# A change to a kernel

A Trainium2 kernel in raw Bass. Each change is traced through the code before it is run; then its result is given, and at the end why.

## The inputs

From the reference program:

~~~python
D_MODEL = 1024
BATCH = 1
SEQ = 1024
DEPTH = 1
CHUNK = 64
RNN_WIDTH = 1024
RNN_HEADS = 8
RNN_HEAD_DIM = RNN_WIDTH // RNN_HEADS
CONV_WIDTH = 4
LRU_C = 8.0
SGU_WIDTH = 1024
SGU_GROUPS = 8
SGU_GROUP_DIM = SGU_WIDTH // SGU_GROUPS
SGU_BLOCK = 2 * CHUNK
D_FF = 3 * D_MODEL
FFN_CONV_WIDTH = 3
N_BRANCHES = 2
N_MOD = 6
EPS = 1e-6
IN_COLS = 2 * RNN_WIDTH + 2 * SGU_WIDTH + N_BRANCHES * D_MODEL
kernel_name = "hybrid_rglru_sgu_convffn_block"
_drawn_inputs = setup_inputs
def setup_inputs(seed: int = 0) -> dict:
    key = jax.random.key(seed)
    ks = jax.random.split(key, 26)
    def nrm(k, shape, scale):
        return jax.random.normal(k, shape, jnp.float32) * scale
    a_c = jax.random.uniform(ks[12], (DEPTH, RNN_WIDTH), jnp.float32, 0.9, 0.999)
    s = a_c ** (1.0 / LRU_C)
    lru_lambda = jnp.log(s) - jnp.log1p(-s)
    return {
        "x": nrm(ks[0], (BATCH, SEQ, D_MODEL), 1.0),
        "c": nrm(ks[1], (BATCH, D_MODEL), 1.0),
        "w_ada": nrm(ks[2], (DEPTH, D_MODEL, N_MOD * D_MODEL), D_MODEL ** -0.5),
        "b_ada": nrm(ks[3], (DEPTH, N_MOD * D_MODEL), 0.02),
        "norm_mix_g": 1.0 + nrm(ks[4], (DEPTH, D_MODEL), 0.05),
        "w_in": nrm(ks[5], (DEPTH, D_MODEL, IN_COLS), D_MODEL ** -0.5),
        "rnn_conv_w": nrm(ks[6], (DEPTH, CONV_WIDTH, RNN_WIDTH), CONV_WIDTH ** -0.5),
        "rnn_conv_b": nrm(ks[7], (DEPTH, RNN_WIDTH), 0.02),
        "lru_w_a": nrm(ks[8], (DEPTH, RNN_HEADS, RNN_HEAD_DIM, RNN_HEAD_DIM), RNN_HEAD_DIM ** -0.5),
        "lru_b_a": nrm(ks[9], (DEPTH, RNN_WIDTH), 0.02),
        "lru_w_x": nrm(ks[10], (DEPTH, RNN_HEADS, RNN_HEAD_DIM, RNN_HEAD_DIM), RNN_HEAD_DIM ** -0.5),
        "lru_b_x": nrm(ks[11], (DEPTH, RNN_WIDTH), 0.02),
        "lru_lambda": lru_lambda,
        "sgu_ln_g": 1.0 + nrm(ks[13], (DEPTH, SGU_WIDTH), 0.05),
        "sgu_ln_b": nrm(ks[14], (DEPTH, SGU_WIDTH), 0.02),
        "sgu_w_s": nrm(ks[15], (DEPTH, SGU_GROUPS, SGU_BLOCK, SGU_BLOCK), SGU_BLOCK ** -0.5),
        "sgu_b_s": 1.0 + nrm(ks[16], (DEPTH, SGU_GROUPS, SGU_BLOCK), 0.1),
        "w_branch_a": nrm(ks[17], (DEPTH, RNN_WIDTH, D_MODEL), RNN_WIDTH ** -0.5),
        "w_branch_b": nrm(ks[18], (DEPTH, SGU_WIDTH, D_MODEL), SGU_WIDTH ** -0.5),
        "w_out": nrm(ks[19], (DEPTH, D_MODEL, D_MODEL), D_MODEL ** -0.5),
        "norm_ffn_g": 1.0 + nrm(ks[20], (DEPTH, D_MODEL), 0.05),
        "w_up": nrm(ks[21], (DEPTH, D_MODEL, 2 * D_FF), D_MODEL ** -0.5),
        "ffn_conv_w": nrm(ks[22], (DEPTH, FFN_CONV_WIDTH, 2 * D_FF), FFN_CONV_WIDTH ** -0.5),
        "ffn_conv_b": nrm(ks[23], (DEPTH, 2 * D_FF), 0.02),
        "w_down": nrm(ks[24], (DEPTH, D_FF, D_MODEL), D_FF ** -0.5),
        "norm_final_g": 1.0 + nrm(ks[25], (D_MODEL,), 0.05),
    }
def setup_inputs(seed=0):
    import zlib
    import numpy as np
    out = dict(_drawn_inputs(seed))
    spreads = {}
    factors = {'lru_b_a': 38.301,
     'lru_b_x': 8.0,
     'sgu_ln_g': 6.996,
     'sgu_ln_b': 28.588,
     'ffn_conv_b': 6.072,
     'rnn_conv_b': 3.577,
     'sgu_b_s': 3.564,
     'norm_ffn_g': 2.725}
    for name, (base, spread) in spreads.items():
        noise = np.random.default_rng([zlib.crc32(name.encode()), seed]).standard_normal(out[name].shape)
        drawn = base * np.exp(spread * noise) if base else spread * noise
        out[name] = __import__('jax').numpy.asarray(drawn.astype(out[name].dtype))
    for name, factor in factors.items():
        out[name] = (out[name] * factor).astype(out[name].dtype)
    return out
~~~

## The kernel

This version passes the check below. Parts that the changes do not touch are left out, as marked.

~~~python
from contextlib import ExitStack
import concourse.bass as bass
from concourse import mybir
F32 = mybir.dt.float32
F32R = mybir.dt.float32r
ALU = mybir.AluOpType
ACT = mybir.ActivationFunctionType
AX = mybir.AxisListType.X
P = 128
HALF = 512
EPS = 1e-6
LRU_C = 8.0
def build(nc, a, out):
    _, S, D = a["x"].shape
    KT = D // P
# ... lines 16 to 31 left out
    for t, rows in enumerate(ROWS):
# ... lines 33 to 54 left out
    with ExitStack() as ctx:
        def sem(name):
            return ctx.enter_context(nc.semaphore(name))
        BASE = (nc.sbuf_base + 31) // 32 * 32
        KB = 1024
        TILE = 4 * S
        OFF = {}
        at = BASE
        for name, size in (("H", 8 * 2 * TILE), ("Y", 8 * 2 * TILE), ("X", 8 * TILE),
                           ("WRAW", 2 * TILE), ("WSP", 4 * TILE), ("T", 4 * TILE), ("BD", 3 * KB),
                           ("C", 4 * KB + 512)):
# ... lines 66 to 69 left out
        def place(name, shape, dt, region, offset=0):
            return nc.alloc_sbuf_tensor_at(name, [P] + shape, dt, offset=OFF[region] + offset)
        QUAD = 8 * HALF * 4
        KH = KT // 2
        HALF_OP = KH * P * 4
        def quad(name, region, offset):
            return place(name, [2, KH, HALF], F32R, region, offset)
        yq = place("yq", [4, 2, KH, HALF], F32R, "Y")
# ... lines 78 to 80 left out
        t1w, t2w = (place(n, [KH, HALF], F32, "H", i * QUAD + QUAD // 2) for i, n in enumerate(("t1w", "t2w")))
        hq = place("hq", [4, 2, KH, HALF], F32R, "MY")
# ... lines 83 to 85 left out
        v1w, v2w, v3w = (place(n, [KH, HALF], F32, "MH", i * QUAD + QUAD // 2) for i, n in enumerate(("v1w", "v2w", "v3w")))
        raw = [place(f"raw{i}", [KH, P], F32, r, o) for i, (r, o) in enumerate(
            [("WRAW", i * HALF_OP) for i in range(4)] + [("T", 0), ("T", HALF_OP)])]
        wop = [place(f"wop{i}", [2, KH, P], F32R, "WSP", 2 * i * HALF_OP) for i in range(4)]
        snap_p1 = place("snap_p1", [HALF], F32, "T", 3 * TILE)
        snap_p5 = place("snap_p5", [HALF], F32, "T", 3 * TILE + 4 * HALF)
        snap_u2 = place("snap_u2", [HALF], F32, "BD")
        snap_u2r = place("snap_u2r", [HALF], F32, "T", 2 * TILE)
        xtok = place("xtok", [NB, D], F32, "Y")
        ada_w = [place(f"ada_w{i}", [KT, HALF], F32, r, o * QUAD) for i, (r, o) in enumerate(
            [("H", 0), ("Y", 3), ("H", 1), ("Y", 2)])]
        x0T = place("x0T", [KT, S], F32, "H", 2 * QUAD)
        tn = place("tn", [KT, S], F32, "X")
# ... lines 99 to 105 stand in the diff
        xc_split = place("xc_split", [2, S], F32R, "X")
        xc = [place(f"xc{i}", [S], F32, "X", (3 - i) * TILE) for i in range(2)]
        gg = [place(f"gg{i}", [S], F32, "X", (4 + i) * TILE) for i in range(2)]
        th, m2 = (place(n, [S], F32, "X", (6 + i) * TILE) for i, n in enumerate(("th", "m2")))
        la_a = place("la_a", [S], F32, "H", 3 * QUAD)
        ti = [place(f"ti{i}", [S], F32, "H", 3 * QUAD + (1 + i) * TILE) for i in range(2)]
# ... lines 112 to 114 left out
        tg = [place(f"tg{i}", [S], F32, "T", (1 + i) * TILE) for i in range(2)]
        ws_raw = place("ws_raw", [G, P], F32, "T", 1 * TILE)
        sbias = place("sbias", [G, P], F32, "H", 3 * QUAD + TILE)
        vhat = place("vhat", [G, P], F32, "H", 3 * QUAD + 2 * TILE)
        wsT = place("wsT", [G, P], F32, "H", 3 * QUAD + 3 * TILE)
        YA_AT = {"b11": ("H", 3), "b22": ("Y", 0), "t1": ("H", 0), "t2": ("H", 1), "t3": ("H", 2), "b21": ("Y", 2), "t4": ("Y", 1)}
        ya_quad = {part: quad(f"ya_{part}", r, o * QUAD) for part, (r, o) in YA_AT.items()}
        ya_raw = {part: place(f"ya_raw_{part}", [KH, HALF], F32, r, o * QUAD + QUAD // 2) for part, (r, o) in YA_AT.items()}
        ya_pair = [place("ya_pair0", [2, S], F32, "T", TILE), place("ya_pair1", [3, S], F32, "H", 3 * QUAD)[:, 0:3:2, :]]
        ma = place("ma", [KH, S], F32, "Y", 3 * QUAD)
        yb_split = [place(f"yb_split{k}", [2, S], F32R, "H", ((3 + k // 2) % 4) * QUAD + k % 2 * 2 * TILE) for k in range(KT)]
        merged_split = place("merged_split", [KT, 2, S], F32R, "MH")
        xT = place("xT", [KT, S], F32, "X")
        mt = place("mt", [S], F32, "T", 3 * TILE)
        to1q, to2q, to3q, to4q = (quad(f"to{i + 1}q", "MY", at * QUAD) for i, at in enumerate((3, 0, 1, 2)))
        to2_last = place("to2_last", [HALF], F32, "T", 3 * TILE)
        snap_o1, snap_o5 = (place(n, [HALF], F32, "T", TILE + i * 4 * HALF) for i, n in enumerate(("snap_o1", "snap_o5")))
        sq_o = place("sq_o", [S], F32, "T", 2 * TILE)
        ada_ring = [place(f"ada_ring{i}", [D], F32, "Y", QUAD + at * TILE) for i, at in enumerate((0, 1, 3))]
        ada_acc = place("ada_acc", [D], F32, "Y", QUAD + 2 * TILE)
        QC = 2 * P
        quarter_ring = [place(f"quarter_ring{i}", [QC], F32, "H", 3 * QUAD + i * 4 * QC) for i in range(4)]
        quarter_acc = place("quarter_acc", [QC], F32, "BD", 2 * KB)
        n22, n12 = (place(n, [KH, HALF], F32, "MH", (i + 1) * QUAD) for i, n in enumerate(("n22", "n12")))
        HID_AT = [("MH", 3 * QUAD), ("MH", 3 * QUAD + QUAD // 2), ("T", TILE), ("MH", 0)]
        hid = [place(f"hid{i}", [2, S], F32R, r, o) for i, (r, o) in enumerate(HID_AT)]
        hidw = [place(f"hidw{i}", [2, S], F32, r, o) for i, (r, o) in enumerate(HID_AT)]
        part_b = [place(f"part_b{i}", [2, HALF], F32R, r, o) for i, (r, o) in enumerate(HID_AT)]
        part_t = [place(f"part_t{i}", [2, HALF], F32R, r, o) for i, (r, o) in enumerate(HID_AT)]
        raw_t = [place(f"raw_t{i}", [2, HALF], F32, r, o) for i, (r, o) in enumerate(HID_AT)]
        part_3 = [place(f"part_3{i}", [2, HALF], F32R, r, o + TILE) for i, (r, o) in enumerate(HID_AT)]
        DK = 2
        D_SIZE = 2 * DK * HALF * 4
# ... lines 148 to 150 left out
        dq = [place(f"dq{i}", [2, DK, HALF], F32, r, o * D_SIZE) for i, (r, o) in enumerate(D_AT)]
        q = place("q", [S], F32, "T", 3 * TILE)
        sq = place("sq", [S], F32, "MY", 3 * QUAD)
        diag = place("diag", [NB, P], F32, "MY", 3 * QUAD + TILE)
        n11_rows, n21 = place("n11_rows", [KH, S], F32, "MH", 3 * QUAD), place("n21", [KH, HALF], F32, "T", TILE)
        n11 = n11_rows[:, :, 0:HALF]
        qf = place("qf", [S], F32, "MH", QUAD)
        sqf = [place(f"sqf{i}", [HALF], F32, "MH", QUAD + TILE + i * 4 * HALF) for i in range(4)]
        fin = place("fin", [KT, S], F32, "MY")
        otok = place("otok", [NB, D], F32, "MY", 8 * TILE)
        coff = [0]
        def const(name, shape, dt=F32):
# ... lines 163 to 165 left out
            t = place(name, shape, dt, "C", coff[0])
# ... lines 167 to 169 left out
        ident = const("ident", [P])
        ones = const("ones", [P])
        mod = const("mod", [6 * KT])
# ... lines 173 to 175 left out
        cact = const("cact", [KT])
        hba = const("hba", [KT])
        hbx = const("hbx", [KT])
        la4 = const("la4", [KT])
        la4n = const("la4n", [KT])
        lt = const("lt", [6, KT])
# ... lines 182 to 189 left out
        dsh = const("dsh", [KH])
        assert coff[0] <= 4 * KB + 512, coff[0]
        def C(name, i=0, n=1):
            c0 = col[name] + i
# ... lines 194 to 202 stand in the diff
            return t[:, :, :].rearrange("p h (b t) -> p (h b) t", t=P)
        consts_made, eps_made, param_T, param_col = sem("consts_made"), sem("eps_made"), sem("param_T"), sem("param_col")
        x_landed = [sem(f"x_landed{i}") for i in range(4)]
        rows_landed = [sem(f"rows_landed{i}") for i in range(2)]
        ada_landed = [[sem(f"ada_landed{p}_{i}") for i in range(2)] for p in range(4)]
# ... lines 208 to 215 stand in the diff
        raw_land = [sem(f"raw_land{i}") for i in range(6)]
        s_made, snapped, joined = sem("s_made"), sem("snapped"), sem("joined")
        bd_landed, bd_hi, bd_lo, bd_done = (sem(x) for x in ("bd_landed", "bd_hi", "bd_lo", "bd_done"))
        tap0, conv_done, xc_hi, xc_lo = (sem(x) for x in ("tap0", "conv_done", "xc_hi", "xc_lo"))
        gelu_done, gates_read, ach, th_ready, w1_ready = (sem(x) for x in ("gelu_done", "gates_read", "scalar_step", "th_ready", "w1_ready"))
        m2_ready, msq_ready, tail_step, scanned, y_ready = (sem(x) for x in ("m2_ready", "msq_ready", "tail_step", "scanned", "y_ready"))
        ya_spilled = [sem(f"ya_spilled{i}") for i in range(2)]
        tg_ready, tg_spilled, tg_back = sem("tg_ready"), [sem(f"tg_spilled{i}") for i in range(2)], [sem(f"tg_back{i}") for i in range(2)]
        zv_ready, ws_landed, ws_masked, ws_psum, ws_ready = (sem(x) for x in ("zv_ready", "ws_landed", "ws_masked", "ws_psum", "ws_ready"))
        r_psum, sbias_ready = sem("r_psum"), sem("sbias_ready")
        v_psum, var_ready, sd_ready, vhat_ready, mix_psum, mixed_ready, zu_ready, yb_ready = (
            sem(x) for x in ("v_psum", "var_ready", "sd_ready", "vhat_ready", "mix_psum", "mixed_ready",
                             "zu_ready", "yb_ready"))
        kept_back, ya_hi, ya_lo = [sem(f"kept_back{i}") for i in range(2)], sem("ya_hi"), sem("ya_lo")
        yb_hi, yb_lo, ma_done, mb_done, mg_hi, mg_lo = (
            sem(x) for x in ("yb_hi", "yb_lo", "ma_done", "mb_done", "mg_hi", "mg_lo"))
        ring_landed, ring_used = [sem(f"ring_landed{s}") for s in range(4)], sem("ring_used")
        ada_sum, ada_psum, mod_ready = (
            sem(x) for x in ("ada_sum", "ada_psum", "mod_ready"))
        x2_ready, sq2_ready, q2_added = (sem(x) for x in ("x2_ready", "sq2_ready", "q2_added"))
        x2_half, sq2_half, q2_half = sem("x2_half"), sem("sq2_half"), sem("q2_half")
        half_done = sem("half_done")
        ss_ready, ss_root, diag_ready, rbc_ready, nt_ready = (
            sem(x) for x in ("ss_ready", "ss_root", "diag_ready", "rbc_ready", "nt_ready"))
        dsh_ready, t_made = sem("dsh_ready"), sem("t_made")
        tap0ab, taps_done = sem("tap0ab"), sem("taps_done")
        ga_ready, g_ready, hid_hi, hid_lo = (sem(x) for x in ("ga_ready", "g_ready", "hid_hi", "hid_lo"))
        part_raw, part_hi, part_lo = sem("part_raw"), sem("part_hi"), sem("part_lo")
        part_out = [sem(f"part_{n}_out") for n in ("b", "t", "3")]
        block_landed = [sem(f"block_landed{i}") for i in range(7)]
        tile_done, down_used, fin_ready, sqf_ready, qf_added = (
            sem(x) for x in ("tile_done", "down_used", "fin_ready", "sqf_ready", "qf_added"))
        o_psum, o_act, o_dve, stored = (sem(x) for x in ("o_psum", "o_act", "o_dve", "stored"))
        H = [slice(h * HALF, (h + 1) * HALF) for h in range(2)]
# ... lines 250 to 345 left out
        def prev_unit(pos, kind, back=1):
# ... lines 347 to 376 left out
        def _(sp):
            def cols(w, c):
                return w[:, :, c:c + P]
            def load_rows(t):
                for name, n in ROWS[t]:
                    c0 = col[name] - t * P
                    sp.dma_start(prow[c0:c0 + n, t, :], row_src[name]).then_inc(rows_landed[min(t, 1)], 16)
            def load_x(i):
                sp.dma_start(xtok[:, 2 * i:2 * i + 2, :], x_tok[:, 2 * i:2 * i + 2, :]).then_inc(x_landed[i], 16)
            def load_modulation(p):
                c0 = (D if p in SCALE_PARTS else 0) + p // 2 * HALF
                for i, k in enumerate((slice(0, KH), slice(KH, KT))):
                    sp.dma_start(ada_w[p][:, k, :], w_ada[:, k, c0:c0 + HALF]).then_inc(ada_landed[p][i], 16)
            def weights(pos, start=0, stop=4):
                kind, u = item = SEQ[pos]
                for name, slot, freed_by in loads[item][start:stop]:
# ... lines 393 to 402 left out
                    else:
                        row, half = int(name[1]) - 1, int(name[2]) - 1
                        w, c0 = {"R": (w_in, row * D + u * P), "ZU": (w_in, 2 * D + (2 * u + row) * P),
# ... lines 406 to 611 left out
        @block.gpsimd
        def _(pool):
            nc.gpsimd.memset(ident[:, :], 0.0).then_inc(consts_made, 1)
            pool.wait_ge(consts_made, 1)
# ... lines 616 to 621 stand in the diff
                a11, a21, a22, a12, s1 = (raw[at[x][0]][:, 0:depth[n0], :] for x in ("A11", "A21", "A22", "A12", "S1"))
                if 0 in parts:
                    if at["S1"][1] is not None:
                        pool.wait_ge(f_lo, at["S1"][1] + 1)
# ... lines 626 to 664 left out
        def _(pe):
            PRODUCTS = ((0, 0), (0, 1), (1, 0))
            def token_sums(psum, h, q=q):
                for j in range(HB):
                    last = nc.tensor.matmul(psum[:, j:j + 1], q[:, h * HALF + j * P:h * HALF + (j + 1) * P],
                                            ones[:, 0:1], start=True, stop=True)
                last.then_inc(ss_ready, 1)
            def norm_scale(h):
                pe.wait_ge(diag_ready, h + 1)
                nc.tensor.matmul(ps[3][:, h, :], ones[:, :],
# ... lines 675 to 679 left out
            def param_columns(t):
                n = sum(n for _, n in ROWS[t])
                return nc.tensor.transpose(ps[0][:, min(t, 1), t * P:t * P + n], prow[0:n, t, :], ident[0:n, 0:n])
            for i in range(NB):
# ... lines 684 to 687 left out
                for m in range(KT):
                    last = nc.tensor.transpose(blocks(ps[XSLOT[i % 3]])[:, m, :], xtok[:, i, m * P:(m + 1) * P], ident[:, :])
                last.then_inc(xT_psum, 1)
# ... lines 691 to 694 left out
            for t in range(1, len(ROWS)):
                last = param_columns(t)
            last.then_inc(param_T, 1)
            pe.wait_ge(cact_ready, 1)
            def column_sums(acc, n, psum):
# ... lines 700 to 744 stand in the diff
                if pos < 2:
                    return
                pe.wait_ge(*outputs_read(pos - 2, tile))
                now = pos - 1
# ... lines 749 to 759 left out
            def three(bank, left, lk, right, rk, first, last, onto=False):
                for w, x in PRODUCTS:
                    done = nc.tensor.matmul(bank, left[:, w, lk, :], right[:, x, rk, :],
                                            start=(first and w == 0 and x == 0), stop=(last and w == 1),
                                            skip_group_check=onto)
                return done
            def product7(bank, n, right, onto=False, row_ready=None):
                ready(n)
                for k in range(depth[n]):
                    if row_ready is not None and k in row_ready:
                        pe.wait_ge(*row_ready[k])
# ... lines 771 to 836 left out
            def normed(k, x, h):
                return BLOCKS[k // KH][h][:, x, k % KH, :]
            FIRST = BANKS[0] + BANKS[1]
            def first_gates():
# ... lines 841 to 870 left out
                pe.wait_ge(s1_ready, 2)
                part_columns(3)
                pe.wait_ge(shift_ready, 2)
# ... lines 874 to 879 left out
            def block_diag(m, banks):
# ... lines 881 to 883 left out
                for j in range(2):
                    for w, x in PRODUCTS:
                        for h in range(2):
                            last = nc.tensor.matmul(banks[j][:, h, :], bd_split[:, w, j, :], xc_split[:, x, H[h]],
                                                    start=(w == 0 and x == 0), stop=(w == 1))
                    last.then_inc(bd_done, 1)
            def between(pos, w):
# ... lines 891 to 894 left out
                if SEQ[pos] == ("ZV", 1) and w == 2:
                    pe.wait_ge(*outputs_read(pos - 1, 0))
                    pe.wait_ge(ws_masked, 1)
                    for g in range(G):
                        last = nc.tensor.transpose(blocks(past[0])[:, g, :], ws_raw[:, g, :], ident[:, :])
                    last.then_inc(ws_psum, 1)
                if SEQ[pos] == ("ZV", 2) and w == 2:
                    pe.wait_ge(*outputs_read(pos - 1, 0))
                    pe.wait_ge(ws_ready, 1)
                    for h in range(2):
                        last = nc.tensor.matmul(past[0][:, h, :], ones[:, :],
                                                wsT[:, 4 * h:4 * h + 4, :].rearrange("p g t -> p (g t)"), start=True, stop=True)
                    last.then_inc(r_psum, 1)
                if pos - 1 in QUARTER_AT:
                    j = QUARTER_AT[pos - 1]
                    if w == 2:
                        pe.wait_ge(*outputs_read(pos - 1, 1))
                        pe.wait_ge(*quarter_used(j, KT - 1))
                        column_sums(quarter_acc, QC // P, past[1][:, 0, 0:QC // P]).then_inc(ada_psum, 1)
                    if w == 4:
                        pe.wait_ge(mod_ready, j + 1)
                if pos in V_BLOCK:
                    b = V_BLOCK[pos]
                    if w == 1:
# ... lines 919 to 921 left out
                        for g in range(G):
                            last = nc.tensor.transpose(blocks(past[0])[:, g, :], vv[:, g, b * P:(b + 1) * P], ident[:, :])
                        last.then_inc(v_psum, 1)
                    if w == 4:
# ... lines 926 to 928 left out
                        for g in range(G):
                            last = nc.tensor.matmul(blocks(past[1])[:, g, :], vhat[:, g, :], wsT[:, g, :], start=True, stop=True)
                        last.then_inc(mix_psum, 1)
# ... lines 932 to 934 left out
            def branch_free(pos):
                def free(s):
                    set_free(pos, s)
                    if s == 1 and pos in SUMS_AT:
# ... lines 939 to 941 left out
                        column_sums(ada_acc, KT, BANKS[(pos - 1) % 2][0][:, 0, 0:KT]).then_inc(ada_psum, 1)
# ... lines 943 to 976 left out
            def proj_unit(pos):
                act_t, val_t = BANKS[pos % 2]
                i, n0, snaps = SEQ[pos][1], first_op[SEQ[pos]], 3 * block_unit[SEQ[pos]]
                rows = [None] * 7
                if i == 0:
                    rows = [{0: (mg_lo, KT - 3), KH - 1: (mg_lo, KT - 1)}]
# ... lines 983 to 1110 left out
            def out_block(i):
# ... lines 1112 to 1122 left out
                for m in range(KT):
                    if i % HB == 0:
                        pe.wait_ge(fin_ready, KT * (i // HB) + m + 1)
                    last = nc.tensor.transpose(blocks(psum)[:, m, :], fin[:, m, i * P:(i + 1) * P], ident[:, :])
                last.then_inc(o_psum, 1)
# ... lines 1128 to 1145 left out
        def _(act):
            epsc = eps_t[:, 0:1]
            def hi(n):
                slot, landed, count = slot_of[n]
                act.wait_ge(landed, count)
                if n >= 4:
                    act.wait_ge(*used_at[n - 4])
                nc.scalar.activation(wop[n % 4][:, 0, 0:depth[n], :], raw[slot][:, 0:depth[n], :], ACT.Copy).then_inc(f_hi, 1)
            def snap(pos, i):
# ... lines 1155 to 1166 left out
                nc.scalar.activation(dst[:, :], src, ACT.Copy).then_inc(snapped, 1)
            def param_copy(t):
                n = sum(n for _, n in ROWS[t])
                nc.scalar.activation(pc[:, t * P:t * P + n], ps[0][:, min(t, 1), t * P:t * P + n], ACT.Copy)\
                    .then_inc(param_col, 1)
            for c in range(4):
# ... lines 1173 to 1178 left out
                for i in (2 * c, 2 * c + 1):
                    if COPIER[i] == 0:
                        act.wait_ge(xT_psum, i + 1)
                        nc.scalar.activation(x0T[:, :, i * P:(i + 1) * P], blocks(ps[XSLOT[i % 3]]), ACT.Copy)\
                            .then_inc(xT_copied[0], 1)
                if c == 1:
# ... lines 1185 to 1187 left out
                    nc.scalar.activation(cact[:, :], C("c", 0, KT), ACT.Tanh, scale=0.5).then_inc(silu_t, 1)
                    act.wait_ge(lam_e, 1)
                    nc.scalar.activation(lt[:, 1, :], lt[:, 0, :], ACT.Exp, scale=-1.0).then_inc(lam_e, 1)
                    act.wait_ge(eps_made, 1)
                    nc.scalar.activation(sd[:, :], epsc, ACT.Sqrt)
            act.wait_ge(x_squared, NB)
            nc.scalar.activation(rs[:, :], ss[:, :], ACT.Sqrt, bias=epsc, scale=1.0 / D).then_inc(x_root, 1)
# ... lines 1195 to 1205 stand in the diff
                                     tn[:, k, :].rearrange("p (h t) -> p h t", t=HALF), ACT.Identity,
                                     bias=mod[:, k:k + 1]).then_inc(norm_hi, 1)
            u_of = ((t1q, t1w[:, :, :], 1), (t2q, t2w[:, :, :], 2), (t3q, tn[:, 0:KH, H[1]], 4), (t4q, tn[:, KH:KT, H[0]], 3))
            def u_high(i):
# ... lines 1210 to 1216 left out
                if i in (0, 3):
                    nc.scalar.activation(dst[:, 0, :, :], src, ACT.Copy).then_inc(sum_hi, 1)
                else:
                    for k in range(KH):
                        bias = mod[:, KH + k:KH + k + 1] if i == 1 else dsh1[:, k:k + 1]
# ... lines 1222 to 1235 stand in the diff
            act.wait_ge(shift_ready, 2)
            norm_high(KH)
            hi(7)
            norm_high(KH + 1)
            norm_high(KT - 2)
            norm_high(KT - 1)
# ... lines 1242 to 1265 left out
            def conv_start(pos):
# ... lines 1267 to 1272 left out
                nc.scalar.activation(xc[m % 2][:, :], flat(BANKS[pos % 2][0]), ACT.Identity, bias=C("rnn_conv_b", m),
                                     scale=C("rnn_conv_w", (CW - 1) * KT + m)).then_inc(tap0, 1)
# ... lines 1275 to 1280 left out
            def block_diag_high(m):
# ... lines 1282 to 1284 left out
                nc.scalar.activation(bd_split[:, 0, :, :], bd_raw[:, :, :], ACT.Copy).then_inc(bd_hi, 1)
            def conv_high(m):
# ... lines 1287 to 1289 left out
                nc.scalar.activation(xc_split[:, 0, :], xc[m % 2][:, :], ACT.Copy).then_inc(xc_hi, 1)
            def gate_pair(m, banks):
                if m == 0:
                    act.wait_ge(lru_consts, 4)
# ... lines 1294 to 1303 left out
            def decay(m, weights, n):
# ... lines 1305 to 1307 left out
                nc.scalar.activation(th[:, :], la_a[:, :], ACT.Tanh, bias=la4n[:, m:m + 1],
                                     scale=la4n[:, m:m + 1]).then_inc(ach, 1)
                act.wait_ge(ach, 2 * m + 1)
                nc.scalar.activation(la_a[:, :], la_a[:, :], ACT.Exp, bias=la4[:, m:m + 1],
                                     scale=la4[:, m:m + 1]).then_inc(ach, 1)
# ... lines 1313 to 1342 left out
            def ya_high(part):
                act.wait_ge(block_landed[BLOCK_ORDER.index(part)], 16)
                nc.scalar.activation(ya_quad[part][:, 0, :, :], ya_raw[part][:, :, :], ACT.Copy).then_inc(ya_hi, 1)
            def yb_high(k):
                act.wait_ge(yb_ready, k + 1)
                act.wait_ge(*used_at[first_op["A", 3] + (0, 1, 2, 4)[k // 2]])
                nc.scalar.activation(yb_split[k][:, 0, :], vv[:, k, :], ACT.Copy).then_inc(yb_hi, 1)
# ... lines 1350 to 1358 left out
            for pos in range(2, AT["B", 0]):
# ... lines 1360 to 1363 left out
                for w in range(7):
# ... lines 1365 to 1382 left out
                    if w == 3:
                        if pos == 2:
                            gate_tanh(1, 1)
                        if SEQ[pos] == ("ZV", 1):
                            act.wait_ge(ws_psum, 1)
                            nc.scalar.activation(wsT[:, :, :], blocks(BANKS[(pos - 1) % 2][0]), ACT.Copy).then_inc(ws_ready, 1)
# ... lines 1389 to 1408 left out
            def merged_high(t):
# ... lines 1410 to 1414 left out
                nc.scalar.activation(merged_split[:, row_of(t), 0, :], xT[:, row_of(t), :], ACT.Copy).then_inc(mg_hi, 1)
# ... lines 1416 to 1428 left out
            def to_high(part):
# ... lines 1430 to 1435 left out
                nc.scalar.activation(dst[:, 0], src, ACT.Copy).then_inc(sum_hi, 1)
# ... lines 1437 to 1494 left out
            def norm_high(n):
                h, k = divmod(n, KT)
                act.wait_ge(nt_ready, n + 1)
                scaled, piece = ((n11, n21), (n12, n22))[h][k // KH][:, k % KH, :], ((h11, h21), (h12, h22))[h][k // KH]
                nc.scalar.activation(piece[:, 0, k % KH, :], scaled, ACT.Identity,
                                     bias=mod[:, 3 * KT + k:3 * KT + k + 1]).then_inc(norm_hi, 1)
# ... lines 1501 to 1516 left out
            def tap(u, s, pos):
# ... lines 1518 to 1529 left out
                nc.scalar.activation(hidw[slot][:, 1 - s, :], flat(BANKS[pos % 2][s]), ACT.Identity, bias=C("ffn_conv_b", f),
                                     scale=C("ffn_conv_w2", f)).then_inc(tap0ab, 1)
# ... lines 1532 to 1535 left out
            def hid_high(u):
                slot = hid_slot(u)
                act.wait_ge(g_ready, u + 1)
                nc.scalar.activation(hid[slot][:, 0, :], hidw[slot][:, 1, :], ACT.Copy).then_inc(hid_hi, 1)
            def part_high(j, part):
# ... lines 1541 to 1564 left out
                nc.scalar.activation(dst[:, 0, :], src, ACT.Copy).then_inc(part_hi, 1)
            def t_high(i):
# ... lines 1567 to 1572 left out
                nc.scalar.activation(dst[:, 0, :, :], src[:, :, :], ACT.Copy).then_inc(sum_hi, 1)
# ... lines 1574 to 1644 left out
            def finish(i):
# ... lines 1646 to 1650 left out
                nc.scalar.activation(fin[:, m, H[h]], xT[:, m, H[h]], ACT.Identity, scale=C("norm_final_g", m))\
# ... lines 1652 to 1672 left out
        def _(dve):
            V = nc.vector
            steps = [0]
            def step_number(ins):
                steps[0] += 1
                ins.then_inc(vch, 1)
                return steps[0]
            def step(ins):
                dve.wait_ge(vch, step_number(ins))
            def lo(n):
                dve.wait_ge(f_hi, n + 1)
                kd = depth[n]
                V.tensor_tensor(wop[n % 4][:, 1, 0:kd, :], raw[slot_of[n][0]][:, 0:kd, :], wop[n % 4][:, 0, 0:kd, :].bitcast(F32),
                                ALU.subtract).then_inc(f_lo, 1)
# ... lines 1687 to 1695 left out
                dve.wait_ge(*used_at[left])
                dve.wait_ge(snapped, base + taken)
                V.tensor_tensor(out_b, in_b, kept[:, :], ALU.add).then_inc(joined, 1)
            def modulation(dst, part, g, k0=0, k1=KT):
# ... lines 1700 to 1706 stand in the diff
                    dve.wait_ge(xT_psum, i + 1)
                    V.tensor_copy(x0T[:, :, i * P:(i + 1) * P], blocks(ps[XSLOT[i % 3]])).then_inc(xT_copied[1], 1)
                if i == 3:
                    dve.wait_ge(silu_t, 1)
                    step(V.tensor_scalar(cact[:, :], cact[:, :], 1.0, 0.5, ALU.add, ALU.mult))
                    V.tensor_tensor(cact[:, :], cact[:, :], C("c", 0, KT), ALU.mult).then_inc(cact_ready, 1)
                    step(V.tensor_scalar(lt[:, 2, :], lam, -1.0, None, ALU.mult))
                    V.tensor_tensor(lt[:, 0, :], lt[:, 2, :], lam, ALU.max).then_inc(lam_e, 1)
# ... lines 1715 to 1736 stand in the diff
                    dve.wait_ge(ada_landed[p][k // KH], 16)
                    if k == mine[0]:
                        ins = V.tensor_scalar(acc[:, :], ada_w[p][:, k, :], cact[:, k:k + 1], None, ALU.mult)
                    else:
                        ins = V.scalar_tensor_tensor(acc[:, :], ada_w[p][:, k, :], cact[:, k:k + 1], acc[:, :], ALU.mult, ALU.add)
                    if k == mine[-1]:
                        ins.then_inc(acc_ready, 1)
                    else:
                        step(ins)
# ... lines 1746 to 1764 stand in the diff
                    for e in range(2):
                        dve.wait_ge(xT_copied[e], COPIER.count(e))
                V.scalar_tensor_tensor(tn[:, k, :], x0T[:, k, :], s1[:, k:k + 1], rbc0[:, :], ALU.mult, ALU.mult).then_inc(tn_ready, 1)
            def norm_low(k):
                dve.wait_ge(norm_hi, k + 1)
                low = yq[:, 0:4:3, :, k, :] if k < KH else yq[:, 1:3, :, k - KH, :]
                V.scalar_tensor_tensor(low[:, :, 1, :], tn[:, k, :].rearrange("p (h t) -> p h t", t=HALF), mod[:, k:k + 1],
                                       low[:, :, 0, :].bitcast(F32), ALU.add, ALU.subtract).then_inc(norm_lo, 1)
# ... lines 1773 to 1775 left out
            def u_low(i):
# ... lines 1777 to 1783 left out
                else:
                    for k in range(KH):
                        bias = mod[:, KH + k:KH + k + 1] if i == 1 else dsh1[:, k:k + 1]
                        dve.wait_ge(sum_hi, (KH + 1) * (i - 1) + k + 2)
# ... lines 1788 to 1815 stand in the diff
            dve.wait_ge(shift_ready, 2)
            V.tensor_tensor(dsh1[:, :], mod[:, KH:KT], mod[:, 0:KH], ALU.subtract).then_inc(dsh_ready, 1)
            lo(6)
# ... lines 1819 to 1825 stand in the diff
            norm_low(6)
            norm_low(7)
            u_sum(t1w[:, :, :], tn[:, 0:KH, H[1]], tn[:, 0:KH, H[0]])
            dve.wait_ge(u_made, 1)
            u_sum(t2w[:, :, :], tn[:, KH:KT, H[1]], t1w[:, :, :])
            u_low(0)
# ... lines 1832 to 1838 stand in the diff
            lo(10)
            u_sum(tn[:, 0:KH, H[1]], tn[:, KH:KT, H[1]], tn[:, 0:KH, H[1]])
            def conv(m, banks, weights, n):
                x, src = xc[m % 2], flat(banks[0])
                dve.wait_ge(tap0, m + 1)
                for d in range(1, CW):
# ... lines 1845 to 1847 left out
                    tap = V.scalar_tensor_tensor(x[:, d:S], src[:, 0:S - d], C("rnn_conv_w", (CW - 1 - d) * KT + m), x[:, d:S],
                                                 ALU.mult, ALU.add)
                    if d < CW - 2:
                        step(tap)
# ... lines 1852 to 1878 left out
            def quarter_piece(j, k):
# ... lines 1880 to 1882 left out
                if k == 0:
                    V.tensor_scalar(w[:, :], w[:, :], cact[:, 0:1], None, ALU.mult).then_inc(ring_used, 1)
                else:
# ... lines 1886 to 1889 left out
                    V.scalar_tensor_tensor(dst[:, :], w[:, :], cact[:, k:k + 1], before[:, :], ALU.mult, ALU.add)\
                     .then_inc(ring_used, 1)
            def quarter_columns(j, bank):
                n, c0 = QC // P, 2 * KT + QC // P * j
                dve.wait_ge(ada_psum, j + 1)
                V.tensor_tensor(mod[:, c0:c0 + n], bank[:, 0, 0:n], C("b_ada", c0, n), ALU.add).then_inc(mod_ready, 1)
# ... lines 1896 to 1910 left out
            def mix_bias(bank):
                dve.wait_ge(r_psum, 1)
                dve.wait_ge(ws_landed, 32)
                for g in range(G):
                    last = V.scalar_tensor_tensor(sbias[:, g, :], blocks(bank)[:, g, :], C("sgu_ln_b", g), sbias[:, g, :],
                                                  ALU.mult, ALU.add)
                last.then_inc(sbias_ready, 1)
# ... lines 1918 to 1960 left out
            for pos in range(2, AT["B", 0]):
# ... lines 1962 to 1966 left out
                for w in range(7):
# ... lines 1968 to 2022 left out
                        if w == 6:
                            gate_a(5)
                            yb_low(7)
                    if item == ("A", 0) and w == 5:
# ... lines 2027 to 2035 stand in the diff
            def ada_piece(e, k):
                slot, landed = ring_place(e, k)
                acc, w, used_before = ada_acc, ada_ring[slot], EARLY + KT * (e - 2) + k
                dve.wait_ge(ring_landed[slot], landed)
                if k == 0:
                    if e > 2:
                        dve.wait_ge(ada_psum, QUARTERS + e - 2)
                    V.tensor_scalar(acc[:, :], w[:, :], cact[:, 0:1], None, ALU.mult).then_inc(ring_used, 1)
                else:
                    dve.wait_ge(ring_used, used_before)
                    V.scalar_tensor_tensor(acc[:, :], w[:, :], cact[:, k:k + 1], acc[:, :], ALU.mult, ALU.add)\
# ... lines 2047 to 2050 left out
            def mod_part(e, bank):
                dve.wait_ge(ada_psum, QUARTERS + e - 1)
                V.tensor_tensor(mod[:, (e + 2) * KT:(e + 3) * KT], bank[:, 0, 0:KT], C("b_ada", (e + 2) * KT, KT), ALU.add)\
                 .then_inc(mod_ready, 1)
            def gate_b(t):
# ... lines 2056 to 2060 left out
                step(V.scalar_tensor_tensor(mt[:, :], tg[t % 2][:, :], 1.0, flat(BANKS[AT["B", t // 2] % 2][t % 2]),
# ... lines 2062 to 2248 left out
            V.tensor_tensor(dsh[:, :], mod[:, 3 * KT + KH:4 * KT], mod[:, 3 * KT:3 * KT + KH], ALU.subtract).then_inc(dsh_ready, 1)
# ... lines 2250 to 2533 left out
~~~

## The check

Each version is built for the chip and then run in the instruction-level simulator with its race detector on. The run must end, and the outputs must be finite and agree with the reference within bounds. A version can fail by a data race, a semaphore race, a deadlock, NaN or inf, wrong values, a read of memory that it has not written, or a refusal by the build. The simulator fills memory that was never written with NaN and refuses most reads of bytes that still belong to an earlier tile. The race detector takes semaphore waits and drains, with what follows from them, as order. Queue order serves between TensorE's matmuls and transposes, except in the row-tile case below; on another engine it does not order a compute instruction's write after an earlier compute instruction's read, whatever the distance. It also counts as data races, when nothing orders them, two engines on one PSUM bank and 32-partition quadrant, reads included; two matmuls from different row tiles of one tiling mode into one bank and quadrant; and two Pool instructions in which different Q7 cores both read or both write the same 16 partitions, the cores being counted from each operand's start partition. A wait on an engine's compute instruction covers its earlier compute instructions. Most reads of SBUF or PSUM bytes last written under another tensor's name are refused, padding included.

## Change 1, to the kernel above

~~~diff
--- before.py
+++ after.py
@@ -99,7 +99,6 @@
         sq0 = place("sq0", [S], F32, "T", 1 * TILE)
         prow = place("prow", [4, P], F32, "T", 2 * TILE)
         diag0 = place("diag0", [NB, P], F32, "T", 3 * TILE)
-        mod_row = place("mod_row", [HALF], F32, "T", 2 * TILE + 4 * HALF)
         rbc0 = place("rbc0", [S], F32, "T", 1 * TILE)
         part_acc = [place(f"part_acc{i}", [HALF], F32, r, o + i % 2 * 4 * HALF) for i, (r, o) in enumerate(
             [("WSP", 3 * TILE), ("WSP", 3 * TILE), ("T", 3 * TILE), ("T", 3 * TILE)])]
@@ -194,9 +193,10 @@
             return pc[:, c0:c0 + n]
         XSLOT = (1, 2, 3)
         SCALE_PARTS = (0, 2)
-        PE_ROWS = ((0, 1, 2, 4), (3, 4, 5), (), ())
+        PE_ROWS = ((0, 1, 2, 4), (2, 3, 4, 5, 6), (), ())
         COPIER = (1, 1, 0, 1, 1, 1, 1, 1)
         ps = [ctx.enter_context(nc.psum_tensor(f"ps{i}", [P, 2, HALF], F32)) for i in range(4)]
+        COLUMNS = [(ps[2][:, 0, :] if p == 1 else ps[3][:, 1, :])[:, KH * p:KH * p + KH] for p in range(4)]
         def flat(t):
             return t[:, :, :].rearrange("p h t -> p (h t)")
         def blocks(t):
@@ -208,8 +208,9 @@
         xT_psum, xT_copied = sem("xT_psum"), [sem("xT_copied_act"), sem("xT_copied_dve")]
         x_squared, x_root, x_diag, x_rbc = sem("x_squared"), sem("x_root"), sem("x_diag"), sem("x_rbc")
         vch, silu_t, cact_ready, lam_e, lru_consts = (sem(x) for x in ("vector_step", "silu_t", "cact_ready", "lam_e", "lru_consts"))
-        rbc_kept, acc_ready, row_sum, row_ready, cols_ready, s1_ready, shift_ready = (
-            sem(x) for x in ("rbc_kept", "acc_ready", "row_sum", "row_ready", "cols_ready", "s1_ready", "shift_ready"))
+        rbc_kept, acc_ready, cols_ready, s1_ready, shift_ready = (
+            sem(x) for x in ("rbc_kept", "acc_ready", "cols_ready", "s1_ready", "shift_ready"))
+        log_root, log_step = sem("log_root"), sem("log_step")
         tn_ready, norm_hi, norm_lo, spilled = sem("tn_ready"), sem("norm_hi"), sem("norm_lo"), sem("spilled")
         u_made, sum_hi, sum_lo = sem("u_made"), sem("sum_hi"), sem("sum_lo")
         f_hi, f_lo, used = sem("f_hi"), sem("f_lo"), sem("used")
@@ -616,6 +617,26 @@
             nc.gpsimd.affine_select(out=ident[:, :], in_=ident[:, :], compare_op=ALU.not_equal, fill=1.0, base=0,
                                     pattern=[[-1, P]], channel_multiplier=1).then_inc(consts_made, 1)
             nc.gpsimd.memset(ones[:, :], 1.0).then_inc(consts_made, 1)
+            lam, TERMS, logs = C("lru_lambda", 0, KT), 9, [0]
+            def log_next(ins):
+                logs[0] += 1
+                ins.then_inc(log_step, 1)
+                pool.wait_ge(log_step, logs[0])
+            pool.wait_ge(log_root, 1)
+            log_next(nc.gpsimd.tensor_tensor(lt[:, 1, :], lt[:, 1, :], lt[:, 2, :], ALU.mult))
+            log_next(nc.gpsimd.tensor_tensor(lt[:, 2, :], lt[:, 1, :], lt[:, 1, :], ALU.mult))
+            log_next(nc.gpsimd.tensor_scalar(lt[:, 3, :], lt[:, 2, :], 1.0 / (2 * TERMS + 1), 1.0 / (2 * TERMS - 1), ALU.mult, ALU.add))
+            for j in range(TERMS - 2, -1, -1):
+                log_next(nc.gpsimd.tensor_tensor(lt[:, 3, :], lt[:, 3, :], lt[:, 2, :], ALU.mult))
+                log_next(nc.gpsimd.tensor_scalar(lt[:, 3, :], lt[:, 3, :], 1.0 / (2 * j + 1), None, ALU.add))
+            log_next(nc.gpsimd.tensor_tensor(lt[:, 3, :], lt[:, 3, :], lt[:, 1, :], ALU.mult))
+            log_next(nc.gpsimd.tensor_scalar(lt[:, 3, :], lt[:, 3, :], -2.0, None, ALU.mult))
+            log_next(nc.gpsimd.tensor_scalar(lt[:, 4, :], lam, 0.0, None, ALU.min))
+            log_next(nc.gpsimd.tensor_tensor(lt[:, 4, :], lt[:, 3, :], lt[:, 4, :], ALU.add))
+            nc.gpsimd.tensor_scalar(la4[:, :], lt[:, 4, :], LRU_C / 2, None, ALU.mult).then_inc(lru_consts, 1)
+            nc.gpsimd.tensor_scalar(la4n[:, :], lt[:, 4, :], -LRU_C / 2, None, ALU.mult).then_inc(lru_consts, 1)
+            nc.gpsimd.tensor_scalar(hba[:, :], C("lru_b_a", 0, KT), 0.5, None, ALU.mult).then_inc(lru_consts, 1)
+            nc.gpsimd.tensor_scalar(hbx[:, :], C("lru_b_x", 0, KT), 0.5, None, ALU.mult).then_inc(lru_consts, 1)
             def weight_sums(item, parts=(0, 1)):
                 n0, at = first_op[item], s_slots[item]
                 made = 4 * block_unit[item]
@@ -700,45 +721,36 @@
                 for j in range(n):
                     last = nc.tensor.matmul(psum[:, j:j + 1], acc[:, j * P:(j + 1) * P], ones[:, 0:1], start=True, stop=True)
                 return last
-            ROW_IN = (ps[3], ps[2])
-            COLS = ps[3][:, 1, :]
             def keep_busy(n, tile):
                 for _ in range(n):
-                    nc.tensor.matmul(COLS, ident[:, :], tile, start=True, stop=True)
-            def modulation_rows(p, rows):
+                    nc.tensor.matmul(ps[3][:, 1, :], ident[:, :], tile, start=True, stop=True)
+            def piece_columns(p, rows):
                 for k in rows:
                     pe.wait_ge(ada_landed[p][k // KH], 16)
-                    nc.tensor.matmul(ROW_IN[p][0:1, 0, :], cact[:, k:k + 1], ada_w[p][:, k, :],
-                                     start=(k == PE_ROWS[p][0]), stop=False)
-            def add_row(p):
-                pe.wait_ge(acc_ready, p + 1)
-                nc.tensor.matmul(ROW_IN[p][0:1, 0, :], ones[:, 0:1], part_acc[p][:, :], start=False, stop=True).then_inc(row_sum, 1)
-            def row_to_columns(p):
-                pe.wait_ge(row_ready, p + 1)
-                for j in range(KH):
-                    last = nc.tensor.matmul(COLS[:, KH * p + j:KH * p + j + 1], mod_row[0:1, j * P:(j + 1) * P], ones[0:1, 0:1],
-                                            start=True, stop=True)
-                last.then_inc(cols_ready, 1)
+                    for j in range(KH):
+                        nc.tensor.matmul(COLUMNS[p][:, j:j + 1], ada_w[p][:, k, j * P:(j + 1) * P], cact[:, k:k + 1],
+                                         start=(k == PE_ROWS[p][0] and j == 0), stop=False, skip_group_check=True)
             def part_columns(p):
                 pe.wait_ge(acc_ready, p + 1)
-                column_sums(part_acc[p], KH, COLS[:, KH * p:KH * p + KH]).then_inc(cols_ready, 1)
+                for j in range(KH):
+                    last = nc.tensor.matmul(COLUMNS[p][:, j:j + 1], part_acc[p][:, j * P:(j + 1) * P], ones[:, 0:1],
+                                            start=not PE_ROWS[p], stop=True, skip_group_check=True)
+                last.then_inc(cols_ready, 1)
             pe.wait_ge(xT_copied[1], COPIER[:6].count(1))
             keep_busy(1, xtok[:, 0, 0:HALF])
-            modulation_rows(0, PE_ROWS[0])
+            piece_columns(0, PE_ROWS[0][:3])
             pe.wait_ge(x_diag, 1)
             for h in range(2):
                 norm = nc.tensor.matmul(ps[1][:, h, :], ones[:, :],
                                         diag0[:, HB * h:HB * h + HB, :].rearrange("p b t -> p (b t)"),
                                         start=True, stop=True)
             norm.then_inc(x_rbc, 1)
-            add_row(0)
-            modulation_rows(1, PE_ROWS[1][:1])
+            piece_columns(0, PE_ROWS[0][3:])
+            part_columns(0)
             pe.wait_ge(param_col, len(ROWS))
-            row_to_columns(0)
-            modulation_rows(1, PE_ROWS[1][1:])
-            add_row(1)
+            piece_columns(1, PE_ROWS[1])
+            part_columns(1)
             pe.wait_ge(s1_ready, 1)
-            row_to_columns(1)
             pe.wait_ge(shift_ready, 1)
             keep_busy(1, ada_w[0][:, 0, :])
             def set_free(pos, tile):
@@ -1195,11 +1207,6 @@
             act.wait_ge(param_T, 2)
             for t in range(1, len(ROWS)):
                 param_copy(t)
-            def row_copy(p):
-                act.wait_ge(row_sum, p + 1)
-                if p:
-                    act.wait_ge(cols_ready, p)
-                nc.scalar.activation(mod_row[0:1, :], (ps[3], ps[2])[p][0:1, 0, :], ACT.Copy).then_inc(row_ready, 1)
             def norm_high(k):
                 act.wait_ge(tn_ready, k + 1)
                 nc.scalar.activation(yq[:, 0:4:3, 0, k, :] if k < KH else yq[:, 1:3, 0, k - KH, :],
@@ -1222,14 +1229,10 @@
                         nc.scalar.activation(dst[:, 0, k, :], src[:, k, :], ACT.Identity, bias=bias).then_inc(sum_hi, 1)
             act.wait_ge(x_rbc, 1)
             nc.scalar.activation(rbc0[:, :], flat(ps[1]), ACT.Copy).then_inc(rbc_kept, 1)
-            row_copy(0)
-            hi(0)
-            row_copy(1)
-            hi(1)
+            for n in range(3):
+                hi(n)
             act.wait_ge(shift_ready, 1)
-            norm_high(0)
-            hi(2)
-            for k in range(1, KH):
+            for k in range(KH):
                 norm_high(k)
             for n in range(3, 7):
                 hi(n)
@@ -1700,7 +1703,6 @@
                 return V.scalar_tensor_tensor(dst[:, k0:k1], mod[:, part * KT + k0:part * KT + k1], 1.0, C(g, k0, k1 - k0),
                                               ALU.add, ALU.mult)
             lam = C("lru_lambda", 0, KT)
-            TERMS = 9
             V.memset(eps_t[:, :], EPS).then_inc(eps_made, 1)
             for i in range(NB):
                 if COPIER[i] == 1:
@@ -1715,22 +1717,7 @@
             def log_start():
                 dve.wait_ge(lam_e, 2)
                 step(V.tensor_scalar(lt[:, 2, :], lt[:, 1, :], 2.0, None, ALU.add))
-                step(V.reciprocal(lt[:, 2, :], lt[:, 2, :]))
-                step(V.tensor_tensor(lt[:, 1, :], lt[:, 1, :], lt[:, 2, :], ALU.mult))
-                step(V.tensor_tensor(lt[:, 2, :], lt[:, 1, :], lt[:, 1, :], ALU.mult))
-                step(V.tensor_scalar(lt[:, 3, :], lt[:, 2, :], 1.0 / (2 * TERMS + 1), 1.0 / (2 * TERMS - 1), ALU.mult, ALU.add))
-            def log_terms(*terms):
-                for j in terms:
-                    step(V.tensor_tensor(lt[:, 3, :], lt[:, 3, :], lt[:, 2, :], ALU.mult))
-                    step(V.tensor_scalar(lt[:, 3, :], lt[:, 3, :], 1.0 / (2 * j + 1), None, ALU.add))
-            def log_end():
-                step(V.tensor_tensor(lt[:, 3, :], lt[:, 3, :], lt[:, 1, :], ALU.mult))
-                step(V.tensor_scalar(lt[:, 4, :], lam, 0.0, None, ALU.min))
-                step(V.scalar_tensor_tensor(lt[:, 4, :], lt[:, 3, :], -2.0, lt[:, 4, :], ALU.mult, ALU.add))
-                V.tensor_scalar(la4[:, :], lt[:, 4, :], LRU_C / 2, None, ALU.mult).then_inc(lru_consts, 1)
-                V.tensor_scalar(la4n[:, :], lt[:, 4, :], -LRU_C / 2, None, ALU.mult).then_inc(lru_consts, 1)
-                V.tensor_scalar(hba[:, :], C("lru_b_a", 0, KT), 0.5, None, ALU.mult).then_inc(lru_consts, 1)
-                V.tensor_scalar(hbx[:, :], C("lru_b_x", 0, KT), 0.5, None, ALU.mult).then_inc(lru_consts, 1)
+                V.reciprocal(lt[:, 2, :], lt[:, 2, :]).then_inc(log_root, 1)
             def mod_pieces(p, ks):
                 acc, mine = part_acc[p], [k for k in range(KT) if k not in PE_ROWS[p]]
                 for k in ks:
@@ -1746,19 +1733,20 @@
             def mod_columns(p):
                 dve.wait_ge(cols_ready, p + 1)
                 c0 = (KT if p in SCALE_PARTS else 0) + p // 2 * KH
-                return V.tensor_tensor(mod[:, c0:c0 + KH], ps[3][:, 1, KH * p:KH * p + KH], C("b_ada", c0, KH), ALU.add)
+                return V.tensor_tensor(mod[:, c0:c0 + KH], COLUMNS[p], C("b_ada", c0, KH), ALU.add)
             def scale_columns(p):
                 step(mod_columns(p))
                 ins = modulation(s1, 1, "norm_mix_g", p // 2 * KH, p // 2 * KH + KH)
                 ins.then_inc(s1_ready, 1)
                 dve.wait_ge(s1_ready, p // 2 + 1)
             dve.wait_ge(cact_ready, 1)
+            mod_pieces(0, (3,))
             log_start()
             dve.wait_ge(x_root, 1)
             step(V.reciprocal(rs[:, :], rs[:, :]))
             V.tensor_tensor(diag0[:, :, :], ident[:, :].unsqueeze(1).to_broadcast([P, NB, P]),
                             rs[:, :].unsqueeze(2).to_broadcast([P, NB, P]), ALU.mult).then_inc(x_diag, 1)
-            mod_pieces(0, (3, 5, 6, 7))
+            mod_pieces(0, (5, 6, 7))
             def normed(k):
                 if k == 0:
                     dve.wait_ge(rbc_kept, 1)
@@ -1788,28 +1776,26 @@
                         last = V.scalar_tensor_tensor(dst[:, 1, k, :], src[:, k, :], bias, dst[:, 0, k, :].bitcast(F32),
                                                       ALU.add, ALU.subtract)
                     last.then_inc(sum_lo, 1)
-            mod_pieces(1, (0, 1, 2))
-            log_terms(7, 6)
+            mod_pieces(1, (0, 1))
             scale_columns(0)
-            mod_pieces(1, (6, 7))
             normed(0)
+            normed(1)
+            mod_pieces(1, (7,))
+            normed(2)
             lo(0)
-            normed(1)
             mod_columns(1).then_inc(shift_ready, 1)
             lo(1)
-            normed(2)
+            normed(3)
             norm_low(0)
             lo(2)
-            norm_low(1)
-            normed(3)
-            norm_low(2)
-            norm_low(3)
-            lo(3)
+            for k in range(1, KH):
+                norm_low(k)
             mod_pieces(2, range(KT))
             mod_pieces(3, range(2))
+            lo(3)
+            mod_pieces(3, range(2, KT))
+            scale_columns(2)
             lo(4)
-            scale_columns(2)
-            mod_pieces(3, range(2, KT))
             normed(4)
             mod_columns(3).then_inc(shift_ready, 1)
             lo(5)
@@ -1819,7 +1805,6 @@
             norm_low(4)
             normed(5)
             lo(7)
-            log_terms(5)
             norm_low(5)
             normed(6)
             normed(7)
@@ -1832,7 +1817,6 @@
             dve.wait_ge(u_made, 2)
             dve.wait_ge(norm_lo, KT)
             u_sum(tn[:, KH:KT, H[0]], tn[:, KH:KT, H[0]], t2w[:, :, :])
-            log_terms(4)
             lo(8)
             lo(9)
             u_low(1)
@@ -2027,9 +2011,6 @@
                         lo(n0 + 7)
                     if (w or m is None) and not (item == ("A", 0) and w == 4):
                         lo(n0 + w + 3)
-                    if pos == 2 and w == 6:
-                        log_terms(3, 2, 1, 0)
-                        log_end()
                     if pos in QUARTER_AT:
                         for k in (QUARTER_OPS if QUARTER_AT[pos] else FIRST_OPS)[w]:
                             quarter_piece(QUARTER_AT[pos], k)
~~~

### Trace

1. Hunks in order.
 - `mod_row` (T, 2*TILE+2 KB) is removed.
 - `PE_ROWS[1]` becomes `(2, 3, 4, 5, 6)`, and `COLUMNS` gives p=1 columns 4:8 of ps[2] bank 0, and p=0,2,3 columns 0:4, 8:12, 12:16 of ps[3] bank 1.
 - `row_sum` and `row_ready` are removed; `log_root` and `log_step` are added.
 - Pool takes the log series, `la4`, `la4n`, `hba`, `hbx` and the `lru_consts` increments.
 - PE: `piece_columns` accumulates columns directly, `part_columns` closes the group, and `pe.wait_ge(param_col, len(ROWS))` now stands after the first `cols_ready` increment.
 - ACT: `row_copy` goes, and `hi(2)` moves ahead of `shift_ready`.
 - DVE: log terms go, and `mod_columns` reads `COLUMNS[p]`.
 - DVE: pieces, `normed`, `lo` and `scale_columns(2)` are reordered.

2. Does the accumulation survive has_written? For p=0, `start=(k == PE_ROWS[p][0] and j == 0)` is true only at k=0, j=0. That clears the bits of ps[3] bank 1, stale `keep_busy` bits included. j=1..3 at k=0 find clear bits and overwrite; k=1, 2, 4 add. `part_columns(0)` has `start=not PE_ROWS[p]`, False, so it adds. The Trainium skill's PSUM page gives this idiom: first_mm only on the first matmul in the bank, with disjoint columns. No matmul into ps[3] bank 1 falls between the two calls, since `norm` goes to ps[1]. p=1 starts at k=2 in ps[2] bank 0 and proceeds likewise. p=2 and 3 have empty rows, so each column is a single started matmul. The sums are right.

3. Are the rows partitioned? p=0: PE 0,1,2,4; DVE 3 then 5,6,7. p=1: PE 2..6; DVE 0,1 then 7. p=2: all on DVE. p=3: 0,1 then 2..7. `mine[0]` and `mine[-1]` match the first and last calls, so `acc_ready` rises 1,2,3,4 in part order.

4. Are the banks free? x blocks use slots 1,2,3,1,2,3,1,2. Block 7 last uses ps[2], copied by DVE. `piece_columns(1)` follows `acc_ready` 1, which DVE raises after its x copies. `piece_columns(0)` waits for five DVE copies, block 5 in ps[3] included. DVE reads ps[3] bank 1 for p=0 while PE writes ps[2] bank 0: different banks. The final `keep_busy` follows `s1_ready` 1 and `shift_ready` 1. p=3 follows `pe.wait_ge(s1_ready, 2)`. No collision appears.

5. Does early `hi(2)` overwrite anything? HALF_OP is 2 KB, so wop[2] is WSP bytes 8192..12287; part_acc[0] begins at 12288 and part_acc[1] at 14336. They overlap wop[3], whose `hi(3)` still follows `act.wait_ge(shift_ready, 1)`, hence `cols_ready` 2. `norm_high(0)` overwrites Y quad 3 (ada_w[1]) behind that same wait. part_acc[2] covers diag0, but `normed(0)` has waited on `rbc_kept`, which follows the PE read.

6. Can ACT and DVE block each other? ACT: hi 0,1,2, then shift_ready, then norm_high 0..3. DVE: scale_columns(0), normed 0,1, row 7, normed 2, lo(0), shift_ready, lo(1), normed 3, norm_low(0), lo(2). lo(0) needs only f_hi 1, and norm_low(0) follows the shift increment. No cycle shows. Moving `scale_columns(2)` behind `acc_ready` 4 is harmless too: PE needs 3 for part 2 and s1_ready 2 before part 3. Where raw[2] is loaded is left out.

7. Is the Pool series ordered? `pool.wait_ge(log_root, 1)` covers the DVE reciprocal and, through `dve.wait_ge(lam_e, 2)`, ACT's lt row 1. Every `log_next` waits on its own completion, so read-after-write on Pool is covered. The loop j=7..0 performs what the removed terms did. `lam` is in the first parameter tile, since DVE reads it at i=3 after only `silu_t`. All operands are SBUF, legal for Pool.

8. Is what `hba` and `hbx` read ordered? Pool reads `C("lru_b_a", 0, KT)` and `C("lru_b_x", 0, KT)` in `pc`, written by ACT's `param_copy(t)`. Pool's only outside waits are `consts_made` and `log_root`. `log_root` descends from `lam_e` 2, raised by ACT's Exp in the c==1 trip. `for t in range(1, len(ROWS)): param_copy(t)` comes on ACT after `x_root`, later than that Exp. If these biases lie in tile 1 or later, nothing orders the write before the Pool read. The removed `log_end` ran at pos 2, long after `rbc_kept`, which follows the copies. The contents of ROWS are left out.

9. Does the moved `param_col` wait matter? `mod_columns(0)` reads `C("b_ada", 8, 4)` after `dve.wait_ge(cols_ready, 1)`, and `modulation` reads norm_mix_g. Formerly PE ran `pe.wait_ge(param_col, len(ROWS))` before `row_to_columns(0)`, so cols_ready 1 carried all parameter copies. Now `part_columns(0)` raises cols_ready before that wait. The waits left behind it are acc_ready 1, x_diag 1 and ada_landed. x_diag descends from x_root, which ACT raises before the later copies. On DVE, `mod_pieces(1, (0, 1))` waits only on a DMA, and `rbc_kept` is first waited on in `normed(0)`, after `scale_columns(0)`. So the read of `pc` is unordered against `param_copy(t)` for t≥1.

10. Which tile holds these? `prow` is `[4, P]`. The named vectors total about 352 rows (c 8, b_ada 48, norms 24, RNN conv 40, LRU 24, SGU 16, FFN conv 192), which could fit in three tiles; four suggests that tile 0 is a short early one with c and lru_lambda. This remains an inference, as ROWS is unseen.

11. Weighing: PSUM accumulation, slots and deadlock close. Two parameter reads have lost their order, the DVE one at `scale_columns(0)` and the Pool one at `hba`/`hbx`. A pass needs b_ada, norm_mix_g and both LRU biases all in tile 0. The forecast is a data race on `pc`, ACT write against DVE or Pool read; where the read truly ran early, unwritten bytes would be the alternative symptom.

Verdict before the run: it fails with a data race (chance of passing: 30 in 100).

### Result

The version failed with a data race.

~~~text
RaceCondition: Single-core race (core 0)
READ(pc_209) without proper synchronization with prior op WRITE(pc_209) which is Activation instruction #15, but this READ is only synchronized with Activation instructions through #14.
Prior Instruction I-10866 : ACT Activation wait:S[param_T]>=2 out=[dt.float32@pc_209_set+128:[[512, 128], [1, 96]]] in=[dt.float32@ps0_set+640:[[1024, 128], [1, 96]], 0, 1, 0] func=ActivationFunctionType.Copy  update:S[param_col]++1
Current Instruction I-14176 : DVE TensorTensor wait:S[cols_ready]>=1 out=[dt.float32@mod_212_set+8:[[48, 128], [1, 4]]] in=[dt.float32@ps3_set+512:[[1024, 128], [1, 4]], dt.float32@pc_209_set+136:[[512, 128], [1, 4]]] op=AluOpType.add  update:S[vector_step]++1
~~~

## Trying a fix

Step 9 found it: the message's DVE add reads b_ada at `pc` 136..139, inside 128..223 written by ACT #15, while `cols_ready` 1 carries only #14. Restore `param_col` before that increment; step 8's Pool bias reads likely need the same wait.

~~~diff
--- before.py
+++ after.py
@@ -636,4 +636,5 @@
             nc.gpsimd.tensor_scalar(la4[:, :], lt[:, 4, :], LRU_C / 2, None, ALU.mult).then_inc(lru_consts, 1)
             nc.gpsimd.tensor_scalar(la4n[:, :], lt[:, 4, :], -LRU_C / 2, None, ALU.mult).then_inc(lru_consts, 1)
+            pool.wait_ge(param_col, len(ROWS))
             nc.gpsimd.tensor_scalar(hba[:, :], C("lru_b_a", 0, KT), 0.5, None, ALU.mult).then_inc(lru_consts, 1)
             nc.gpsimd.tensor_scalar(hbx[:, :], C("lru_b_x", 0, KT), 0.5, None, ALU.mult).then_inc(lru_consts, 1)
@@ -747,6 +748,6 @@
             norm.then_inc(x_rbc, 1)
             piece_columns(0, PE_ROWS[0][3:])
+            pe.wait_ge(param_col, len(ROWS))
             part_columns(0)
-            pe.wait_ge(param_col, len(ROWS))
             piece_columns(1, PE_ROWS[1])
             part_columns(1)
~~~

`cols_ready` 1 again follows every parameter copy, so `b_ada` and `norm_mix_g` are ordered on DVE; Pool waits itself before both biases. ACT makes the copies before it waits for `x_rbc`, and they need nothing from the later Pool or PE work, so no cycle arises. No space or semaphore is added. The remaining risk is a hidden second fault, such as the unseen load order behind the early `hi(2)`. Chance of passing: 83 in 100.

The patched version passed the check.

The pass confirms the PE move, which cures the reported race; the patched version was not run on a chip. The Pool wait rests on a guess at the left-out ROWS: no run reported `hba` or `hbx`, or tested that wait alone, so it may be more order than needed. Given up are the overlaps of `part_columns(0)`, and of Pool's last two constants, with the parameter copies. The unseen load order behind `hi(2)` caused no failure here.

## Why change 1 failed

The deciding rule comes from the stated check: semaphore waits and drains, with what follows from them, count as order. Before the change, PE's `param_col` wait stood ahead of `row_to_columns(0)`, whose last matmul raised `cols_ready`, so DVE inherited the copies through it. A chip is exposed too: the Trainium skill's architecture overview says engines run in parallel unless a semaphore separates them, so DVE could take `b_ada` before it is written.

The trace in hindsight. The trace's forecast was right, and step 9 decided it with the reported pair.

Step 11 overstates in "Two parameter reads have lost their order": step 8 had left the Pool reads conditional on ROWS, and the run reported the DVE read alone. The pass of the patched version does not settle the Pool reads, since it orders them in either case.

Step 9's "waits only on a DMA" omits `step`'s own `vector_step` wait, and its list of remaining PE waits omits `xT_copied[1]` and the earlier `cact_ready`. Step 8's "only outside waits are `consts_made` and `log_root`" overcounts, since Pool itself raises `consts_made`. None of these carries the missing order.

Step 10's inference holds for `b_ada`, which the message puts in a later tile; its reading of tile 0 as short stays unproven. The pass bears out steps 2, 4, 5 and 6 on PSUM, slots and progress under this check.

To carry over. When work before a semaphore increment is replaced, or a wait moves past that increment, list every write that the consumer relied on through that increment, including data unrelated to the increment's own result.
